# A change to a kernel

A Trainium2 kernel in Tile. Each change is traced through the code before it is run; then its result is given, and at the end why.

## The inputs

From the reference program:

~~~python
D_MODEL = 1024
BATCH = 1
SEQ = 1024
DEPTH = 1
ATTN_HEADS = 8
HEAD_DIM = 64
ATTN_WIDTH = ATTN_HEADS * HEAD_DIM
CONV_WIDTH = D_MODEL - ATTN_WIDTH
CONV_KERNEL = 31
D_FF = 2816
FFN_KERNEL = 3
BLOCK_Q = 128
IN_WIDTH = 3 * ATTN_WIDTH + 2 * CONV_WIDTH
EPS = 1e-6
kernel_name = "hybrid_stickbreak_conformer_convffn"
_drawn_inputs = setup_inputs
def setup_inputs(seed: int = 0) -> dict:
    key = jax.random.key(seed)
    ks = jax.random.split(key, 16)
    f32 = jnp.float32
    out_scale = (2.0 * DEPTH) ** -0.5
    def nrm(k, shape, s):
        return jax.random.normal(k, shape, f32) * s
    return {
        "x": jax.random.normal(ks[0], (BATCH, SEQ, D_MODEL), f32),
        "norm1_g": 1.0 + nrm(ks[1], (DEPTH, D_MODEL), 0.02),
        "w_in": nrm(ks[2], (DEPTH, D_MODEL, IN_WIDTH), D_MODEL ** -0.5),
        "q_norm_g": 1.0 + nrm(ks[3], (DEPTH, HEAD_DIM), 0.02),
        "k_norm_g": 1.0 + nrm(ks[4], (DEPTH, HEAD_DIM), 0.02),
        "conv_dw_w": nrm(ks[5], (DEPTH, CONV_KERNEL, CONV_WIDTH), CONV_KERNEL ** -0.5),
        "conv_dw_b": nrm(ks[6], (DEPTH, CONV_WIDTH), 0.01),
        "conv_ln_g": 1.0 + nrm(ks[7], (DEPTH, CONV_WIDTH), 0.02),
        "conv_ln_b": nrm(ks[8], (DEPTH, CONV_WIDTH), 0.01),
        "w_out": nrm(ks[9], (DEPTH, D_MODEL, D_MODEL), D_MODEL ** -0.5 * out_scale),
        "norm2_g": 1.0 + nrm(ks[10], (DEPTH, D_MODEL), 0.02),
        "w_up": nrm(ks[11], (DEPTH, D_MODEL, 2 * D_FF), D_MODEL ** -0.5),
        "ffn_dw_w": nrm(ks[12], (DEPTH, FFN_KERNEL, D_FF), FFN_KERNEL ** -0.5),
        "ffn_dw_b": nrm(ks[13], (DEPTH, D_FF), 0.01),
        "w_down": nrm(ks[14], (DEPTH, D_FF, D_MODEL), D_FF ** -0.5 * out_scale),
    }
def setup_inputs(seed=0):
    import zlib
    import numpy as np
    out = dict(_drawn_inputs(seed))
    spreads = {}
    factors = {'norm1_g': 5.309,
     'q_norm_g': 8.0,
     'k_norm_g': 8.0,
     'conv_dw_b': 8.0,
     'conv_ln_g': 22.666,
     'conv_ln_b': 46.503,
     'norm2_g': 5.506,
     'ffn_dw_b': 32.201}
    for name, (base, spread) in spreads.items():
        noise = np.random.default_rng([zlib.crc32(name.encode()), seed]).standard_normal(out[name].shape)
        drawn = base * np.exp(spread * noise) if base else spread * noise
        out[name] = __import__('jax').numpy.asarray(drawn.astype(out[name].dtype))
    for name, factor in factors.items():
        out[name] = (out[name] * factor).astype(out[name].dtype)
    return out
~~~

## The kernel

This version passes the check below.

~~~python
from contextlib import ExitStack, contextmanager
import concourse.bass as bass
import concourse.tile as tile
from concourse import mybir
from concourse._compat import with_exitstack
from concourse.masks import make_identity
F32 = mybir.dt.float32
F32R = mybir.dt.float32r
BF16 = mybir.dt.bfloat16
AF = mybir.ActivationFunctionType
ALU = mybir.AluOpType
AX = mybir.AxisListType
PSUM = bass.MemoryType.PSUM
P = 128
S = 1024
D = 1024
NT = S // P
ND = D // P
H = 8
DH = 64
CW = 512
KC = 31
DFF = 2816
NF = DFF // P
KF = 3
EPS = 1e-6
BIG = 1e30
CHUNKS = [2, 3, 3, 3, 3, 3, 3, 2]
LATE = 1 << 20
SIDE_TAPS = 10
WR = 1
WL = 10
@with_exitstack
def kernel_body(
    ctx: ExitStack,
    tc: tile.TileContext,
    x: bass.AP,
    norm1_g: bass.AP,
    w_in: bass.AP,
    q_norm_g: bass.AP,
    k_norm_g: bass.AP,
    conv_dw_w: bass.AP,
    conv_dw_b: bass.AP,
    conv_ln_g: bass.AP,
    conv_ln_b: bass.AP,
    w_out: bass.AP,
    norm2_g: bass.AP,
    w_up: bass.AP,
    ffn_dw_w: bass.AP,
    ffn_dw_b: bass.AP,
    w_down: bass.AP,
    out: bass.AP,
):
    nc = tc.nc
    x, out = x[0], out[0]
    w_in, w_out, w_up, w_down = w_in[0], w_out[0], w_up[0], w_down[0]
    x_t = x.rearrange("(t p) d -> t p d", p=P)
    out_t = out.rearrange("(t p) d -> t p d", p=P)
    w_in_k = w_in.rearrange("(k p) n -> p k n", p=P)
    w_up_k = w_up.rearrange("(k p) n -> p k n", p=P)
    ctx.enter_context(nc.allow_low_precision("float32r operands are exact splits of float32"))
    ctx.enter_context(nc.allow_non_contiguous_dma("per-channel parameters"))
    def f32(ap):
        return ap.bitcast(F32)
    @contextmanager
    def late(offset=LATE):
        tc.cur_priority += offset
        yield
        tc.cur_priority -= offset
    cst = ctx.enter_context(tc.tile_pool(name="cst", bufs=1))
    def psum_pools(phase, z, s, o, order="zso"):
        c = ExitStack()
        pools = {n: c.enter_context(tc.tile_pool(name=f"ps{n}{phase}", bufs=b, space=PSUM, reuse_waits="tile"))
                 for n, b in sorted(dict(z=z, s=s, o=o).items(), key=lambda e: order.index(e[0])) if b}
        return c, [pools.get(n) for n in "zso"]
    ps_ctx, (psz, pss, pso) = psum_pools(0, 1, 3, 3)
    dram = ctx.enter_context(tc.tile_pool(name="dram", bufs=1, space=bass.MemoryType.DRAM))
    x_part = [dram.tile([P, D], F32, tag=f"xp{t}", name=f"x_part{t}") for t in range(NT)]
    x2_d = [dram.tile([P, D], F32, tag=f"x2{t}", name=f"x2_d{t}") for t in range(NT)]
    act_d = [dram.tile([P, S], F32, tag=f"act{f}", name=f"act_d{f}") for f in range(NF)]
    def const(shape, dt, name):
        return cst.tile(shape, dt, tag=name, name=name)
    ident = const([P, P], F32, "ident")
    make_identity(nc, ident)
    ident_b = const([P, P], BF16, "ident_b")
    nc.vector.tensor_copy(ident_b, ident)
    ident_r = const([P, P], F32R, "ident_r")
    nc.vector.tensor_copy(ident_r, ident)
    zero_b = const([P, P], BF16, "zero_b")
    nc.vector.memset(zero_b, 0.0)
    mask_b = const([P, P], BF16, "mask_b")
    nc.gpsimd.affine_select(mask_b, zero_b, pattern=[[-1, P]], base=0, channel_multiplier=1,
                            compare_op=ALU.is_gt, fill=-BIG)
    expo = const([P, 16], F32, "expo")
    nc.vector.memset(expo, -0.5)
    cols_a = const([P, P], F32, "cols_a")
    cols_b = const([P, P], F32, "cols_b")
    NC = CW // P
    sizes = [("q", 1), ("k", 1), ("cb", NC), ("lg", NC), ("lb", NC), ("fb", NF), ("fw", KF * NF)]
    at, n_rows = {}, 0
    for name, size in sizes:
        at[name] = n_rows
        n_rows += size
    def load_params():
        rows_a, rows_b = conv_out[:, 3, :P], conv_out[:, 3, P:2 * P]
        for name, src in (("cb", conv_dw_b), ("lg", conv_ln_g), ("lb", conv_ln_b), ("fb", ffn_dw_b)):
            n = src.shape[1] // P
            nc.sync.dma_start(rows_a[at[name]:at[name] + n, :], src[0].rearrange("(r p) -> r p", p=P))
        for name, src in (("q", q_norm_g), ("k", k_norm_g)):
            for j in range(2):
                nc.sync.dma_start(rows_a[at[name]:at[name] + 1, j * DH:(j + 1) * DH], src)
        nc.sync.dma_start(rows_a[at["fw"]:at["fw"] + KF * NF, :], ffn_dw_w[0].rearrange("j (f p) -> (j f) p", p=P))
        nc.sync.dma_start(rows_b[:KC * NC, :], conv_dw_w[0].rearrange("j (c p) -> (j c) p", p=P))
        for rows, cols, n in ((rows_a, cols_a, n_rows), (rows_b, cols_b, KC * NC)):
            pt = pso.tile([P, 512], F32, tag="s", name="params")
            nc.tensor.transpose(pt[:, :n], rows[:n, :], ident[:n, :n])
            nc.vector.tensor_copy(cols[:, :n], pt[:, :n])
    def par(name, i):
        return cols_a[:, at[name] + i:at[name] + i + 1]
    def tap(c, j):
        return cols_b[:, j * NC + c:j * NC + c + 1]
    def rstd(dst, sums, scale):
        nc.gpsimd.tensor_scalar(dst, sums, scale, EPS, op0=ALU.mult, op1=ALU.add)
        nc.gpsimd.tensor_tensor(dst, dst, expo[:, :dst.shape[-1]], op=ALU.pow)
    def split(hi, lo, src):
        nc.scalar.copy(hi, src)
        nc.vector.tensor_tensor(lo, src, f32(hi), op=ALU.subtract)
    def mm3(ps, a_hi, a_lo, b_hi, b_lo, first, last):
        nc.tensor.matmul(ps, a_hi, b_hi, start=first, stop=False)
        nc.tensor.matmul(ps, a_hi, b_lo, start=False, stop=False)
        nc.tensor.matmul(ps, a_lo, b_hi, start=False, stop=last)
    small = ctx.enter_context(tc.tile_pool(name="small", bufs=4))
    mix_ctx = ExitStack()
    mixp = mix_ctx.enter_context(tc.tile_pool(name="mixp", bufs=1, reuse_waits="tile"))
    attn_out = mixp.tile([P, ND // 2, S], F32, tag="attn_out", name="attn_out")
    qkv_ctx = ExitStack()
    qkvp = qkv_ctx.enter_context(tc.tile_pool(name="qkvp", bufs=1, reuse_waits="tile"))
    xs = []
    for tag in ("v0", "k0", "q0", "k1", "q1", "v1"):
        tile_of = qkvp.tile([P, 2, D], F32, tag=tag, name=f"x_{tag}")
        if tag not in ("v0", "k0"):
            xs.append(tile_of)
    convp = qkv_ctx.enter_context(tc.tile_pool(name="convp", bufs=1, reuse_waits="tile"))
    conv_out = convp.tile([P, ND // 2, S], F32, tag="conv_out", name="conv_out")
    in_ctx = ExitStack()
    hp = in_ctx.enter_context(tc.tile_pool(name="hp", bufs=1, side="right", reuse_waits="tile"))
    wp = in_ctx.enter_context(tc.tile_pool(name="wp", bufs=2, side="right", reuse_waits="tile"))
    cp = in_ctx.enter_context(tc.tile_pool(name="cp", bufs=1, side="right", reuse_waits="tile"))
    HS = S // 2
    h_hi, h_lo = [], []
    for n in range(2):
        h_hi.append(hp.tile([P, ND, HS], F32R, tag=f"hh{n}", name=f"h_hi{n}"))
        h_lo.append(hp.tile([P, ND, HS], F32R, tag=f"hl{n}", name=f"h_lo{n}"))
    g1 = attn_out[:, 0, :]
    nc.scalar.dma_start(g1, norm1_g.to_broadcast([P, D]))
    def transposed(hi, lo, src, t):
        for i in range(2):
            pt = pss.tile([P, 4, P], F32, tag="s", name=f"hT{t}_{i}")
            for k in range(4):
                nc.tensor.transpose(pt[:, k, :], src[:, (4 * i + k) * P:(4 * i + k + 1) * P], ident)
            where = (slice(None), slice(4 * i, 4 * i + 4), slice((t % 4) * P, (t % 4 + 1) * P))
            split(hi[t // 4][where], lo[t // 4][where], pt)
    def norm_in(t):
        xt = xs[t // 2][:, t % 2, :]
        sq = small.tile([P, 1], F32, tag="sq", name=f"sq{t}")
        rs = small.tile([P, 1], F32, tag="rs", name=f"rs{t}")
        nc.scalar.activation(attn_out[:, 1 + t % 3, :], xt, AF.Square, accum_out=sq)
        rstd(rs, sq, 1.0 / D)
        nc.vector.scalar_tensor_tensor(xt, xt, rs, g1, op0=ALU.mult, op1=ALU.mult)
        transposed(h_hi, h_lo, xt, t)
    def load_w(pool, src, shape, name, hi_tag="whl", bufs=8, raw_bufs=2):
        raw = pool.tile([P] + shape, F32, tag="raw", name=f"raw_{name}", bufs=raw_bufs)
        nc.sync.dma_start(raw, src)
        hi = pool.tile([P] + shape, F32R, tag=hi_tag, name=f"hi_{name}", bufs=bufs)
        lo = pool.tile([P] + shape, F32R, tag=hi_tag, name=f"lo_{name}", bufs=bufs)
        split(hi, lo, raw)
        return hi, lo
    qkv = {}
    def project(part, blk):
        col = {"q": 0, "k": 512, "v": 1024}[part] + blk * 256
        ws = [load_w(wp, w_in_k[:, 4 * i:4 * i + 4, col:col + 256], [4, 256], f"{part}{blk}_{i}") for i in range(2)]
        dst = qkvp.tile([P, NT, 256], F32, tag=f"{part}{blk}", name=f"{part}{blk}")
        qkv[part, blk] = dst
        for pair in range(NT // 2):
            ps = pso.tile([P, 2, 256], F32, tag="s", name=f"{part}{blk}_{pair}")
            n = pair // 2
            for i in range(2):
                yield
                tok = slice((pair % 2 * 2 + i) * P, (pair % 2 * 2 + i + 1) * P)
                for k in range(ND):
                    hi, lo = ws[k // 4]
                    mm3(ps[:, i, :], h_hi[n][:, k, tok], h_lo[n][:, k, tok], hi[:, k % 4, :], lo[:, k % 4, :],
                        k == 0, k == ND - 1)
            d = dst[:, 2 * pair:2 * pair + 2, :]
            if part == "v":
                nc.scalar.copy(d, ps)
                continue
            sq = small.tile([P, 8], F32, tag="sq", name=f"sq_{part}{blk}_{pair}")
            rs = small.tile([P, 8], F32, tag="rs", name=f"rs_{part}{blk}_{pair}")
            dh = d.rearrange("p t (h d) -> p (t h) d", d=DH)
            ph = ps.rearrange("p t (h d) -> p (t h) d", d=DH)
            for i in range(8):
                nc.scalar.activation(dh[:, i, :], ph[:, i, :], AF.Square, accum_out=sq[:, i:i + 1])
            rstd(rs, sq, 1.0 / DH)
            for i in range(8):
                nc.scalar.activation(dh[:, i, :], ph[:, i, :], AF.Copy, scale=rs[:, i:i + 1])
    def glu(c):
        cpad = cp.tile([P, KC - 1 + S], F32, tag="cpad", name=f"cpad{c}", bufs=4)
        nc.vector.memset(cpad[:, :KC - 1], 0.0)
        body = cpad[:, KC - 1:]
        ws = {}
        for part, base in (("b", 3 * 512 + CW), ("a", 3 * 512)):
            col = base + c * P
            ws[part] = load_w(wp, w_in_k[:, :, col:col + P], [ND, P], f"glu_{part}{c}")
        yield
        for n in range(2):
            cols = slice(n * 512, (n + 1) * 512)
            for part in "ba":
                hi, lo = ws[part]
                ps = pso.tile([P, 512], F32, tag="s", name=f"glu_{part}{c}_{n}")
                for k in range(ND):
                    mm3(ps, hi[:, k, :], lo[:, k, :], h_hi[n][:, k, :], h_lo[n][:, k, :], k == 0, k == ND - 1)
                if part == "b":
                    nc.scalar.activation(body[:, cols], ps, AF.Sigmoid)
                else:
                    nc.vector.tensor_tensor(body[:, cols], ps, body[:, cols], op=ALU.mult)
        acc, own = conv_out[:, c, :], psz.tile([P, S], F32, tag="z", name=f"conv{c}")
        with late():
            nc.vector.tensor_scalar(own, cpad[:, 0:S], tap(c, 0), par("cb", c), op0=ALU.mult, op1=ALU.add)
            for j in range(1, KC):
                src = cpad[:, j:j + S]
                if j < KC - SIDE_TAPS:
                    nc.vector.scalar_tensor_tensor(own, src, tap(c, j), own, op0=ALU.mult, op1=ALU.add)
                elif j == KC - SIDE_TAPS:
                    nc.scalar.activation(acc, src, AF.Copy, scale=tap(c, j))
                else:
                    term = attn_out[:, j % 4, :]
                    nc.scalar.activation(term, src, AF.Copy, scale=tap(c, j))
                    nc.gpsimd.tensor_tensor(acc, acc, term, op=ALU.add)
            nc.vector.tensor_tensor(acc, own, acc, op=ALU.add)
    ys = {}
    def conv_norm(t):
        pt = pss.tile([P, 512], F32, tag="s", name=f"ln{t}")
        for c in range(4):
            nc.tensor.transpose(pt[:, c * P:(c + 1) * P], conv_out[:, c, t * P:(t + 1) * P], ident)
        st = small.tile([P, 6], F32, tag="st", name=f"st{t}")
        mv = small.tile([P, 2], F32, tag="mv", name=f"mv{t}")
        rs = small.tile([P, 1], F32, tag="lr", name=f"lr{t}")
        nc.vector.bn_stats(st, pt)
        nc.vector.bn_aggr(mv, st)
        rstd(rs, mv[:, 1:2], 1.0)
        if t % 2 == 0:
            ys[t // 2] = cp.tile([P, 2, 512], F32, tag="cpad", name=f"y{t}", bufs=4)
        nc.vector.tensor_scalar(ys[t // 2][:, t % 2, :], pt, mv[:, 0:1], rs, op0=ALU.subtract, op1=ALU.mult)
    def conv_swish(n, c):
        pt = pss.tile([P, 512], F32, tag="s", name=f"lnT{n}_{c}")
        for i in range(4):
            nc.tensor.transpose(pt[:, i * P:(i + 1) * P], ys[2 * n + i // 2][:, i % 2, c * P:(c + 1) * P], ident)
        dst = conv_out[:, c, n * 512:(n + 1) * 512]
        sg = cp.tile([P, 512], F32, tag="cpad", name=f"sg{n}_{c}", bufs=4)
        nc.scalar.activation(sg, pt, AF.Sigmoid, scale=par("lg", c), bias=par("lb", c))
        nc.scalar.activation(dst, pt, AF.Identity, scale=par("lg", c), bias=par("lb", c))
        nc.vector.tensor_tensor(dst, dst, sg, op=ALU.mult)
    v0, glu0 = project("v", 0), glu(0)
    warm = const([P, 1], F32, "warm")
    nc.scalar.activation(warm, expo[:, :1], AF.Sigmoid)
    nc.sync.dma_start(xs[0][:, 0, :], x_t[0])
    next(v0)
    for t in range(1, 4):
        nc.sync.dma_start(xs[t // 2][:, t % 2, :], x_t[t])
    for t in range(4):
        norm_in(t)
        next(v0)
    next(glu0)
    for t in range(4, NT):
        nc.sync.dma_start(xs[t // 2][:, t % 2, :], x_t[t])
    load_params()
    qgain = const([P, 1], F32, "qgain")
    nc.vector.tensor_scalar(qgain, par("q", 0), par("k", 0), DH ** -0.5, op0=ALU.mult, op1=ALU.mult)
    for t in range(4, NT):
        norm_in(t)
    for part in [glu0, v0] + [glu(c) for c in range(1, CW // P)]:
        for _ in part:
            pass
    for part, blk in (("k", 0), ("q", 0), ("k", 1), ("q", 1), ("v", 1)):
        if part == "v":
            for n in range(2):
                for i in range(4):
                    conv_norm(4 * n + i)
                for c in range(CW // P):
                    conv_swish(n, c)
        for _ in project(part, blk):
            pass
    in_ctx.close()
    ps_ctx.close()
    ps_ctx, (psz, pss, pso) = psum_pools(1, 2, 3, 2)
    one = ps_ctx.enter_context(tc.tile_pool(name="ps_one", bufs=1, space=PSUM)).tile([P, 1], F32, tag="one", name="one")
    nc.vector.memset(one, 1.0)
    at_ctx = ExitStack()
    ap_ = at_ctx.enter_context(tc.tile_pool(name="attn", bufs=2, side="right", reuse_waits="tile"))
    wo = at_ctx.enter_context(tc.tile_pool(name="wo", bufs=1, side="right", reuse_waits="tile"))
    def load_wo(wo, raws, bufs, k):
        raw = raws.tile([P, D], F32, tag="xt", name=f"rawo{k}", bufs=bufs)
        nc.sync.dma_start(raw, w_out[k * P:(k + 1) * P, :])
        hi = wo.tile([P, D], F32R, tag=f"hi{k % 4}", name=f"hio{k}")
        lo = wo.tile([P, D], F32R, tag=f"lo{k % 4}", name=f"loo{k}")
        split(hi, lo, raw)
        return hi, lo
    def out_proj(pool, bufs, t, src, ws, add):
        tok = slice(t * P, (t + 1) * P)
        parts = {}
        def piece(n, kk):
            cols = slice(n * 512, (n + 1) * 512)
            if not parts:
                parts["hi"] = pool.tile([P, 4, P], F32R, tag="mh", name=f"mh{t}", bufs=bufs)
                parts["lo"] = pool.tile([P, 4, P], F32R, tag="ml", name=f"ml{t}", bufs=bufs)
                split(parts["hi"], parts["lo"], src[:, :, tok])
            if kk == 0:
                parts["ps"] = pso.tile([P, 512], F32, tag="s", name=f"op{t}_{n}")
            for k in (kk, kk + 1):
                mm3(parts["ps"], parts["hi"][:, k, :], parts["lo"][:, k, :], ws[k][0][:, cols], ws[k][1][:, cols],
                    k == 0, k == 3)
            if kk == 2:
                add(n, cols, parts["ps"])
        return [lambda n=n, kk=kk: piece(n, kk) for n in range(2) for kk in (0, 2)]
    w_conv = {}
    def out_proj_conv(t):
        tile_of = {}
        def load():
            tile_of["x"] = ap_.tile([P, D], F32, tag="xt", name=f"xt{t}", bufs=2)
            nc.sync.dma_start(tile_of["x"], x_t[t])
        def add(n, cols, ps):
            xt = tile_of["x"]
            nc.vector.tensor_tensor(xt[:, cols], ps, xt[:, cols], op=ALU.add)
            if n == 1:
                nc.sync.dma_start(x_part[t], xt)
        first, *rest = out_proj(ap_, 1, t, conv_out, w_conv, add)
        return [lambda: (load(), first())] + rest
    n_nb = 4
    nbs = []
    turn = 0
    def token_split(src, name, tag, bufs, e=0):
        t = ap_.tile([P, NT, 2, DH], F32R, tag=tag, name=name, bufs=bufs)
        nc.gpsimd.tensor_scalar(t[:, :, e, :], src, 1.0, 0.0, op0=ALU.mult, op1=ALU.add)
        nc.gpsimd.tensor_tensor(t[:, :, 1 - e, :], src, f32(t[:, :, e, :]), op=ALU.subtract)
        return t
    def prep_k(h):
        blk, c0 = h // 4, (h % 4) * DH
        kst = ap_.tile([P, S], F32R, tag="kst", name=f"kst{h}", bufs=2)
        khl = token_split(qkv["k", blk][:, :, c0:c0 + DH], f"khl{h}", "khl", 1)
        for half in range(2):
            pt = pss.tile([P, 512], F32R, tag="s", name=f"kT{h}_{half}")
            for i in range(4):
                nc.tensor.transpose(pt[:, i * P:(i + 1) * P],
                                    khl[:, 4 * half + i, :, :].rearrange("p a d -> p (a d)"), ident_r)
            nc.vector.tensor_copy(kst[:, half * 512:(half + 1) * 512], f32(pt))
        return kst
    def prep_v(h):
        blk, c0 = h // 4, (h % 4) * DH
        return token_split(qkv["v", blk][:, :, c0:c0 + DH], f"vst{h}", "vst", 2, e=h % 2)
    def prep_q(h, half):
        blk, c0 = h // 4, (h % 4) * DH
        qd = ap_.tile([P, 4, 2, DH], F32, tag="qd", name=f"qd{h}_{half}", bufs=1)
        src = qkv["q", blk][:, 4 * half:4 * half + 4, c0:c0 + DH]
        nc.gpsimd.tensor_scalar(qd, src.unsqueeze(2).to_broadcast([P, 4, 2, DH]), 1.0, 0.0,
                                op0=ALU.mult, op1=ALU.add)
        pt = pss.tile([P, 512], F32, tag="s", name=f"qT{h}_{half}")
        for i in range(4):
            nc.tensor.transpose(pt[:, i * P:(i + 1) * P], qd[:, i, :, :].rearrange("p a d -> p (a d)"), ident)
        qh = ap_.tile([P, 512], F32R, tag="qh", name=f"qh{h}_{half}")
        ql = ap_.tile([P, 512], F32R, tag="ql", name=f"ql{h}_{half}")
        nc.scalar.activation(qh, pt, AF.Identity, scale=qgain)
        nc.vector.scalar_tensor_tensor(ql, pt, qgain, f32(qh), op0=ALU.mult, op1=ALU.subtract)
        return qh, ql
    NG = NT // 2
    n_groups = H * NG
    ksts, vsts, qs, wts, nbq = {}, {}, {}, {}, {}
    po = None
    def prep(i):
        h, g = divmod(i, NG)
        if g == 0:
            ksts[h] = prep_k(h)
        if g % 2 == 0:
            qs[h, g // 2] = prep_q(h, g // 2)
        if g == 0:
            vsts[h] = prep_v(h)
    def scores(i, u):
        nonlocal turn
        h, g = divmod(i, NG)
        tb = 2 * g + u
        w = (tb + 1) * P
        qh, ql = qs[h, g // 2]
        kst = ksts[h]
        tq = slice((tb % 4) * P, (tb % 4 + 1) * P)
        nb = nbs[turn % n_nb]
        turn += 1
        o = S - w
        wt = ap_.tile([P, S], F32, tag="wt", name=f"wt{h}_{tb}", bufs=6)
        wts[i, u], nbq[i, u] = wt, nb
        def half(n):
            c0, c1 = n * 512, min(w, (n + 1) * 512)
            m = max(c1 - c0, 256)
            z = psz.tile([P, 512], F32, tag="z", name=f"z{h}_{tb}_{n}")
            nc.tensor.matmul(z[:, :m], qh[:, tq], kst[:, c0:c0 + m], start=True, stop=False)
            if tb // 4 == n:
                nc.tensor.matmul(z[:, tb * P - c0:w - c0], ident_b, mask_b, start=False, stop=False)
            nc.tensor.matmul(z[:, :m], ql[:, tq], kst[:, c0:c0 + m], start=False, stop=True)
            nc.scalar.activation(nb[:, o + c0:o + c1], z[:, :c1 - c0], AF.Sigmoid, scale=-1.0)
            nc.scalar.activation(wt[:, c0:c1], z[:, :c1 - c0], AF.Sigmoid)
        return [lambda n=n: half(n) for n in range((w + 511) // 512)]
    def weights(i, u):
        w = (2 * (i % NG) + u + 1) * P
        o = S - w
        wt, nb = wts[i, u], nbq[i, u]
        rev = nb[:, S - 1:o - 1:-1] if o else nb[:, S - 1::-1]
        return [lambda: nc.vector.tensor_tensor_scan(rev, rev, one.to_broadcast([P, w]), 1.0, op0=ALU.mult, op1=ALU.bypass),
                lambda: nc.gpsimd.tensor_tensor(wt[:, :w], wt[:, :w], nb[:, o + 1:S + 1], op=ALU.mult)]
    def values(i, sp):
        h, g = divmod(i, NG)
        vst = vsts[h]
        d = {}
        def turned():
            nonlocal po
            if g % 2 == 0 and sp == 0:
                po = pso.tile([P, 2, 256], F32, tag="s", name=f"po{h}_{g}")
            d["po"] = po
            d["pt"] = pt = pss.tile([P, 2, 256], F32, tag="s", name=f"wT{h}_{g}_{sp}")
            for j in range(2):
                sb = 2 * sp + j
                for u in range(2):
                    dst = pt[:, j, u * P:(u + 1) * P]
                    if sb > 2 * g + u:
                        nc.tensor.matmul(dst, zero_b, ident_b, start=True, stop=True)
                    else:
                        nc.tensor.transpose(dst, wts[i, u][:, sb * P:(sb + 1) * P], ident)
        def high():
            d["th"] = ap_.tile([P, 2, 256], F32R, tag="th", name=f"th{h}_{g}_{sp}")
            nc.scalar.copy(d["th"], d["pt"])
        def low():
            d["tl"] = ap_.tile([P, 2, 256], F32R, tag="tl", name=f"tl{h}_{g}_{sp}")
            nc.vector.tensor_tensor(d["tl"], d["pt"], f32(d["th"]), op=ALU.subtract)
        def products():
            for j in range(2):
                sb = 2 * sp + j
                vs = vst[:, sb, :, :].rearrange("p a d -> p (a d)")
                nc.tensor.matmul(d["po"][:, g % 2, :], vs, d["th"][:, j, :], start=sb == 0, stop=False)
                nc.tensor.matmul(d["po"][:, g % 2, :], vs, d["tl"][:, j, :], start=False, stop=sb == 2 * g + 1)
        return [turned, high, low, products]
    def finish(i):
        h, g = divmod(i, NG)
        e = h % 2
        a, b = slice(e * DH, (e + 1) * DH), slice((1 - e) * DH, (2 - e) * DH)
        dst = attn_out[a, h // 2, (g // 2) * 512:(g // 2 + 1) * 512]
        flat = po.rearrange("p a t -> p (a t)")
        nc.scalar.copy(dst, flat[b, :])
        nc.vector.tensor_tensor(dst, flat[a, :], dst, op=ALU.add)
    between = [lambda k=k: w_conv.__setitem__(k, load_wo(wo, ap_, 2, 4 + k)) for k in range(4)]
    for t in range(NT):
        between += out_proj_conv(t)
    n_between = len(between)
    at_value = {"t": (0, 1, 4, 6), "h": (2, 3, 5, 7), "l": (2.1, 3.2, 5.2, 7.1), "p": (3.3, 5.3, 7.2, 7.3)}
    at_score = ((1.5, 2.5), (4.2, 5.1))
    at_weight = ((0.5, 2.6), (4.1, 6.1))
    if True:
        prep(0)
        for i in range(n_nb):
            nbs.append(ap_.tile([P, S + 1], F32, tag=f"nb{i}", name=f"nb{i}", bufs=1))
            nc.vector.memset(nbs[i][:, S:S + 1], 1.0)
        for i in range(-2, n_groups):
            seq = []
            if 0 <= i:
                for sp in range(i % NG + 1):
                    seq += [(at_value[w][sp], f) for w, f in zip("thlp", values(i, sp))]
            if 0 <= i + 1 < n_groups:
                for u in range(2):
                    seq += list(zip(at_weight[u], weights(i + 1, u)))
            if i + 2 < n_groups:
                for u in range(2):
                    seq += list(zip(at_score[u], scores(i + 2, u)))
            for _, f in sorted(seq, key=lambda e: e[0]):
                f()
            if i >= 0 and i % 2 == 1:
                finish(i)
            if i + 3 < n_groups:
                prep(i + 3)
            for _ in range((i + 3) * n_between // (n_groups + 2) - (i + 2) * n_between // (n_groups + 2)):
                between.pop(0)()
    at_ctx.close()
    ps_ctx.close()
    ps_ctx, (psz, pss, pso) = psum_pools(2, 4, 1, 2, "osz")
    qkv_ctx.close()
    up_ctx = ExitStack()
    wu = up_ctx.enter_context(tc.tile_pool(name="wu", bufs=2, side="right", reuse_waits="tile"))
    ffn_ctx = ExitStack()
    ffn = ffn_ctx.enter_context(tc.tile_pool(name="ffn", bufs=1, side="right", reuse_waits="tile"))
    B = {}
    for name in ("11", "21", "T1", "T4", "T3", "T2", "22"):
        B[name] = [ffn.tile([P, 4, HS], F32R, tag=f"{name}{part}", name=f"b{name}{part}") for part in ("h", "l")]
    op_ctx = ExitStack()
    wa = op_ctx.enter_context(tc.tile_pool(name="wa", bufs=1, reuse_waits="tile"))
    op = op_ctx.enter_context(tc.tile_pool(name="op", bufs=1, reuse_waits="tile"))
    g2_row = op.tile([P, D], F32, tag="h2", name="g2_row", bufs=2)
    nc.scalar.dma_start(g2_row, norm2_g[0].rearrange("(o d) -> o d", o=1).to_broadcast([P, D]))
    g2 = pss.tile([P, D], F32, tag="g2", name="g2")
    nc.vector.tensor_copy(g2, g2_row)
    w_attn = [load_wo(wa, wa, 3, k) for k in range(4)]
    x2, tsum = {}, {}
    def load_x(t):
        x2[t] = wa.tile([P, D], F32, tag="xt", name=f"x2_{t}", bufs=3)
        nc.sync.dma_start(x2[t], x_part[t])
    def norm_out(t):
        xt = x2[t]
        sq = small.tile([P, 1], F32, tag="sq", name=f"sq2_{t}")
        rs = small.tile([P, 1], F32, tag="rs", name=f"rs2_{t}")
        h2 = op.tile([P, D], F32, tag="h2", name=f"h2_{t}", bufs=2)
        nc.scalar.activation(h2, xt, AF.Square, accum_out=sq)
        rstd(rs, sq, 1.0 / D)
        nc.vector.scalar_tensor_tensor(h2, xt, rs, g2, op0=ALU.mult, op1=ALU.mult)
        where = (slice(None), slice(None), slice((t % 4) * P, (t % 4 + 1) * P))
        pts = []
        for i in range(2):
            pt = psz.tile([P, 4, P], F32, tag="z", name=f"h2T{t}_{i}")
            for k in range(4):
                nc.tensor.transpose(pt[:, k, :], h2[:, (4 * i + k) * P:(4 * i + k + 1) * P], ident)
            pts.append(pt)
        def both(name, src, lo_engine=nc.vector):
            hi, lo = [part[where] for part in B[name]]
            nc.scalar.copy(hi, src)
            lo_engine.tensor_tensor(lo, src, f32(hi), op=ALU.subtract)
        if t < 4:
            for k, pt in (("1", pts[0]), ("4", pts[1])):
                tsum[k] = op.tile([P, 4, P], F32, tag=f"t{k}", name=f"t{k}_{t}")
                nc.scalar.copy(tsum[k], pt)
            both("11", pts[0])
            both("21", pts[1])
            return
        b12, b22 = pts
        for k in "23":
            tsum[k] = op.tile([P, 4, P], F32, tag=f"t{k}", name=f"t{k}_{t}")
        t1, t2, t3, t4 = [tsum[k] for k in "1234"]
        nc.scalar.copy(t3, b12)
        nc.vector.tensor_tensor(t1, b12, t1, op=ALU.subtract)
        nc.vector.tensor_tensor(t2, b22, t1, op=ALU.subtract)
        nc.vector.tensor_tensor(t3, b22, t3, op=ALU.subtract)
        both("22", b22)
        nc.gpsimd.tensor_tensor(t4, t4, t2, op=ALU.subtract)
        both("T2", t2)
        both("T1", t1)
        both("T3", t3, nc.gpsimd)
        both("T4", t4, nc.gpsimd)
    ORDER = "o0 o1 n0 o4 o2 n4 n1 o5 n5 w n2 o6 o3 n6 n3 o7 n7".split()
    def load_up(f):
        raws = []
        for b in (0, DFF):
            raw = (fp if f % 2 else wu).tile([P, ND, P], F32, tag="raw", name=f"rawu{f}_{b}", bufs=2)
            nc.sync.dma_start(raw, w_up_k[:, :, b + f * P:b + (f + 1) * P])
            raws.append(raw)
        return raws
    def sums_up(f, raws):
        A = {}
        def both(name, src):
            right = name == "11"
            t = (wu if right else fp).tile([P, 2, 4, P], F32R, tag="w", name=f"a{name}_{f}", bufs=WR if right else WL)
            A[name] = (t[:, 0], t[:, 1])
            split(*A[name], src)
        (a11, a12), (a21, a22) = [(raw[:, :4, :], raw[:, 4:, :]) for raw in raws]
        s1 = fp.tile([P, 4, P], F32, tag="s1", name=f"s1_{f}")
        tt = nc.vector.tensor_tensor
        with late(-LATE if f == 0 else 0):
            both("11", a11)
            both("12", a12)
        tt(s1, a21, a22, op=ALU.add)
        tt(a21, a11, a21, op=ALU.subtract)
        tt(a11, s1, a11, op=ALU.subtract)
        both("S2", a11)
        both("S1", s1)
        both("S3", a21)
        tt(a12, a12, a11, op=ALU.subtract)
        both("S4", a12)
        both("22", a22)
        return A
    def out_proj_attn(t):
        def add(n, cols, ps):
            nc.vector.tensor_tensor(x2[t][:, cols], ps, x2[t][:, cols], op=ALU.add)
        load_x(t)
        for f in out_proj(op, 1, t, attn_out, w_attn, add):
            f()
        nc.sync.dma_start(x2_d[t], x2[t])
    raw_next = None
    for step in ORDER:
        if step[0] == "w":
            raw_next = load_up(0)
        else:
            (out_proj_attn if step[0] == "o" else norm_out)(int(step[1]))
    op_ctx.close()
    mix_ctx.close()
    fp_ctx = ExitStack()
    fp = fp_ctx.enter_context(tc.tile_pool(name="fp", bufs=2, reuse_waits="tile"))
    def up(f, A):
        def product(a, b):
            ps = (pso.tile([P, 512], F32, tag="s", name=f"u{f}_{a}") if a in ("11", "12") else
                  psz.tile([P, 512], F32, tag="z", name=f"u{f}_{a}"))
            (ah, al), (bh, bl) = A[a], B[b]
            for k in range(4):
                mm3(ps, ah[:, k, :], al[:, k, :], bh[:, k, :], bl[:, k, :], k == 0, k == 3)
            return ps
        tt = nc.vector.tensor_tensor
        g = fp.tile([P, S], F32, tag="g", name=f"g{f}")
        v = fp.tile([P, S], F32, tag="v", name=f"v{f}")
        y = fp.tile([P, S], F32, tag="y", name=f"y{f}")
        g0, g1, v0, v1 = g[:, :HS], g[:, HS:], v[:, :HS], v[:, HS:]
        nc.scalar.copy(v0, product("11", "11"))
        tt(g0, product("12", "21"), v0, op=ALU.add)
        tt(g1, product("S2", "T2"), v0, op=ALU.add)
        tt(v0, product("S3", "T3"), g1, op=ALU.add)
        p5 = product("S1", "T1")
        tt(g1, p5, g1, op=ALU.add)
        tt(v1, p5, v0, op=ALU.add)
        tt(g1, product("S4", "22"), g1, op=ALU.add)
        tt(v0, product("22", "T4"), v0, op=ALU.add)
        nc.scalar.activation(y, g, AF.Identity, scale=par("fw", (KF - 1) * NF + f), bias=par("fb", f))
        for j in range(1, KF):
            nc.vector.scalar_tensor_tensor(y[:, j:], g[:, :S - j], par("fw", (KF - 1 - j) * NF + f), y[:, j:],
                                           op0=ALU.mult, op1=ALU.add)
        nc.scalar.activation(y, y, AF.Silu)
        tt(y, v, y, op=ALU.mult)
        nc.sync.dma_start(act_d[f], y)
    A = sums_up(0, raw_next)
    for f in range(NF):
        if f + 1 < NF:
            raw_next = load_up(f + 1)
        up(f, A)
        if f + 1 < NF:
            A = sums_up(f + 1, raw_next)
    n_split = 0
    def load_split(pool, bufs, src, name):
        nonlocal n_split
        raw = (wu, fp)[n_split % 2].tile([P, D], F32, tag="raw", name=f"raw_{name}", bufs=2)
        n_split += 1
        nc.sync.dma_start(raw, src)
        hi = pool.tile([P, D], F32R, tag="w", name=f"hi_{name}", bufs=bufs)
        lo = pool.tile([P, D], F32R, tag="w", name=f"lo_{name}", bufs=bufs)
        split(hi, lo, raw)
        return hi, lo
    def load_chunk(f0, n, pool, bufs):
        return [(load_split(pool, bufs, w_down[f * P:(f + 1) * P, :], f"wd{f}"),
                 load_split(pool, bufs, act_d[f], f"act{f}")) for f in range(f0, f0 + n)]
    chunk = load_chunk(0, CHUNKS[0], fp, WL)
    ffn_ctx.close()
    dn = up_ctx.enter_context(tc.tile_pool(name="dn", bufs=1, side="right", reuse_waits="tile"))
    acc = [fp.tile([P, D], F32, tag="gvy"[t % 3], name=f"acc{t}") if t < 6 else
           dn.tile([P, D], F32, tag=f"acc{t}", name=f"acc{t}") for t in range(NT)]
    f0 = 0
    for i, n in enumerate(CHUNKS):
        nxt = load_chunk(f0 + n, CHUNKS[i + 1], dn, 26) if i + 1 < len(CHUNKS) else None
        for t in range(NT):
            tok = slice(t * P, (t + 1) * P)
            if i == 0:
                nc.sync.dma_start(acc[t], x2_d[t])
            for half in range(2):
                cols = slice(half * 512, (half + 1) * 512)
                ps = psz.tile([P, 512], F32, tag="z", name=f"dn{i}_{t}_{half}")
                for j, ((wh, wl), (ah, al)) in enumerate(chunk):
                    mm3(ps, ah[:, tok], al[:, tok], wh[:, cols], wl[:, cols], j == 0, j == n - 1)
                nc.vector.tensor_tensor(acc[t][:, cols], ps, acc[t][:, cols], op=ALU.add)
            if i == len(CHUNKS) - 1:
                nc.sync.dma_start(out_t[t], acc[t])
        chunk = nxt
        f0 += n
    up_ctx.close()
    fp_ctx.close()
    ps_ctx.close()
_INS = ['x', 'norm1_g', 'w_in', 'q_norm_g', 'k_norm_g', 'conv_dw_w', 'conv_dw_b', 'conv_ln_g', 'conv_ln_b',
        'w_out', 'norm2_g', 'w_up', 'ffn_dw_w', 'ffn_dw_b', 'w_down']
_OUTS = [((1, 1024, 1024), 'float32')]
def kernel(**inputs):
    import numpy as _np
    import concourse.bacc as _bacc
    import concourse.tile as _tile
    from concourse import mybir as _mybir
    from concourse.bass_utils import run_bass_kernel_spmd as _run
    nc = _bacc.Bacc("TRN2", target_bir_lowering=False, num_devices=1)
    arrays, args = {}, []
    for name in _INS:
        a = _np.ascontiguousarray(inputs[name])
        arrays[f"in_{name}_dram"] = a
        args.append(nc.dram_tensor(f"in_{name}_dram", a.shape, _mybir.dt.from_np(a.dtype), kind="ExternalInput").ap())
    for i, (shape, dtype) in enumerate(_OUTS):
        dt = _mybir.dt.from_np(_np.dtype(dtype))
        args.append(nc.dram_tensor(f"out_{i}_dram", shape, dt, kind="ExternalOutput").ap())
    with _tile.TileContext(nc, schedule_with_timeline_sim=True) as tc:
        kernel_body(tc, *args)
    r = _run(nc, [arrays], core_ids=[0])
    got = tuple(r.results[0][f"out_{i}_dram"] for i in range(len(_OUTS)))
    return got[0]
~~~

## The check

Each version is built for the chip and then run in the instruction-level simulator with its race detector on. The run must end, and the outputs must be finite and agree with the reference within bounds. A version can fail by a data race, a semaphore race, a deadlock, NaN or inf, wrong values, a read of memory that it has not written, or a refusal by the build. The simulator fills memory that was never written with NaN and refuses most reads of bytes that still belong to an earlier tile. Tile gives a tile its slot at its first write; tiles of one tag take their slots in the order in which the code first writes them, while other ready work may be reordered; a deadlock over slots is found when the kernel is built. The race detector takes semaphore waits and drains, with what follows from them, as order. Queue order serves between TensorE's matmuls and transposes, except in the row-tile case below; on another engine it does not order a compute instruction's write after an earlier compute instruction's read, whatever the distance. It also counts as data races, when nothing orders them, two engines on one PSUM bank and 32-partition quadrant, reads included; two matmuls from different row tiles of one tiling mode into one bank and quadrant; and two Pool instructions in which different Q7 cores both read or both write the same 16 partitions, the cores being counted from each operand's start partition. A wait on an engine's compute instruction covers its earlier compute instructions. Most reads of SBUF or PSUM bytes last written under another tensor's name are refused, padding included.

## Change 1, to the kernel above

~~~diff
--- before.py
+++ after.py
@@ -28,8 +28,6 @@
 CHUNKS = [2, 3, 3, 3, 3, 3, 3, 2]
 LATE = 1 << 20
 SIDE_TAPS = 10
-WR = 1
-WL = 10
 @with_exitstack
 def kernel_body(
     ctx: ExitStack,
@@ -283,7 +281,7 @@
         for _ in part:
             pass
     for part, blk in (("k", 0), ("q", 0), ("k", 1), ("q", 1), ("v", 1)):
-        if part == "v":
+        if (part, blk) == ("q", 1):
             for n in range(2):
                 for i in range(4):
                     conv_norm(4 * n + i)
@@ -293,11 +291,14 @@
             pass
     in_ctx.close()
     ps_ctx.close()
-    ps_ctx, (psz, pss, pso) = psum_pools(1, 2, 3, 2)
-    one = ps_ctx.enter_context(tc.tile_pool(name="ps_one", bufs=1, space=PSUM)).tile([P, 1], F32, tag="one", name="one")
+    ps_ctx, (psz, pss, pso) = psum_pools(1, 2, 4, 2)
+    one = const([P, 1], F32, "one")
     nc.vector.memset(one, 1.0)
     at_ctx = ExitStack()
     ap_ = at_ctx.enter_context(tc.tile_pool(name="attn", bufs=2, side="right", reuse_waits="tile"))
+    for tag, words, bufs in (("wt", S, 6), ("m", S, 1), ("khl", S, 1), ("kst", S, 2), ("qd", 512, 1), ("qh", 512, 2),
+                             ("ql", 512, 2), ("vst", S, 2)):
+        ap_.tile([P, words], F32, tag=tag, name=f"place_{tag}", bufs=bufs)
     wo = at_ctx.enter_context(tc.tile_pool(name="wo", bufs=1, side="right", reuse_waits="tile"))
     def load_wo(wo, raws, bufs, k):
         raw = raws.tile([P, D], F32, tag="xt", name=f"rawo{k}", bufs=bufs)
@@ -312,8 +313,8 @@
         def piece(n, kk):
             cols = slice(n * 512, (n + 1) * 512)
             if not parts:
-                parts["hi"] = pool.tile([P, 4, P], F32R, tag="mh", name=f"mh{t}", bufs=bufs)
-                parts["lo"] = pool.tile([P, 4, P], F32R, tag="ml", name=f"ml{t}", bufs=bufs)
+                m = pool.tile([P, 2, 4, P], F32R, tag="m", name=f"m{t}", bufs=bufs)
+                parts["hi"], parts["lo"] = m[:, 0], m[:, 1]
                 split(parts["hi"], parts["lo"], src[:, :, tok])
             if kk == 0:
                 parts["ps"] = pso.tile([P, 512], F32, tag="s", name=f"op{t}_{n}")
@@ -487,7 +488,7 @@
                 between.pop(0)()
     at_ctx.close()
     ps_ctx.close()
-    ps_ctx, (psz, pss, pso) = psum_pools(2, 4, 1, 2, "osz")
+    ps_ctx, (psz, pss, pso) = psum_pools(2, 6, 0, 2, "ozs")
     qkv_ctx.close()
     up_ctx = ExitStack()
     wu = up_ctx.enter_context(tc.tile_pool(name="wu", bufs=2, side="right", reuse_waits="tile"))
@@ -497,16 +498,18 @@
     for name in ("11", "21", "T1", "T4", "T3", "T2", "22"):
         B[name] = [ffn.tile([P, 4, HS], F32R, tag=f"{name}{part}", name=f"b{name}{part}") for part in ("h", "l")]
     op_ctx = ExitStack()
-    wa = op_ctx.enter_context(tc.tile_pool(name="wa", bufs=1, reuse_waits="tile"))
     op = op_ctx.enter_context(tc.tile_pool(name="op", bufs=1, reuse_waits="tile"))
+    wa_ctx = ExitStack()
+    wa = wa_ctx.enter_context(tc.tile_pool(name="wa", bufs=1, reuse_waits="tile"))
     g2_row = op.tile([P, D], F32, tag="h2", name="g2_row", bufs=2)
     nc.scalar.dma_start(g2_row, norm2_g[0].rearrange("(o d) -> o d", o=1).to_broadcast([P, D]))
-    g2 = pss.tile([P, D], F32, tag="g2", name="g2")
-    nc.vector.tensor_copy(g2, g2_row)
-    w_attn = [load_wo(wa, wa, 3, k) for k in range(4)]
+    g2 = [psz.tile([P, 512], F32, tag="z", name=f"g2_{i}") for i in range(2)]
+    for i in range(2):
+        nc.vector.tensor_copy(g2[i], g2_row[:, i * 512:(i + 1) * 512])
+    w_attn = [load_wo(wa, op, 3, k) for k in range(4)]
     x2, tsum = {}, {}
     def load_x(t):
-        x2[t] = wa.tile([P, D], F32, tag="xt", name=f"x2_{t}", bufs=3)
+        x2[t] = op.tile([P, D], F32, tag="xt", name=f"x2_{t}", bufs=3)
         nc.sync.dma_start(x2[t], x_part[t])
     def norm_out(t):
         xt = x2[t]
@@ -515,7 +518,9 @@
         h2 = op.tile([P, D], F32, tag="h2", name=f"h2_{t}", bufs=2)
         nc.scalar.activation(h2, xt, AF.Square, accum_out=sq)
         rstd(rs, sq, 1.0 / D)
-        nc.vector.scalar_tensor_tensor(h2, xt, rs, g2, op0=ALU.mult, op1=ALU.mult)
+        for i in range(2):
+            cols = slice(i * 512, (i + 1) * 512)
+            nc.vector.scalar_tensor_tensor(h2[:, cols], xt[:, cols], rs, g2[i], op0=ALU.mult, op1=ALU.mult)
         where = (slice(None), slice(None), slice((t % 4) * P, (t % 4 + 1) * P))
         pts = []
         for i in range(2):
@@ -548,23 +553,24 @@
         both("T1", t1)
         both("T3", t3, nc.gpsimd)
         both("T4", t4, nc.gpsimd)
-    ORDER = "o0 o1 n0 o4 o2 n4 n1 o5 n5 w n2 o6 o3 n6 n3 o7 n7".split()
+    ORDER = "o0 o1 n0 o4 o2 n4 n1 o5 n5 w n2 o3 o6 n6 n3 o7 c n7 u".split()
     def load_up(f):
         raws = []
         for b in (0, DFF):
-            raw = (fp if f % 2 else wu).tile([P, ND, P], F32, tag="raw", name=f"rawu{f}_{b}", bufs=2)
+            raw = (op.tile([P, ND, P], F32, tag="xt", name=f"rawu{f}_{b}", bufs=3) if f % 2 else
+                   wu.tile([P, ND, P], F32, tag="raw", name=f"rawu{f}_{b}", bufs=2))
             nc.sync.dma_start(raw, w_up_k[:, :, b + f * P:b + (f + 1) * P])
             raws.append(raw)
         return raws
     def sums_up(f, raws):
         A = {}
         def both(name, src):
-            right = name == "11"
-            t = (wu if right else fp).tile([P, 2, 4, P], F32R, tag="w", name=f"a{name}_{f}", bufs=WR if right else WL)
+            pool, tag, bufs = {"11": (wu, "w", 1), "22": (op, "m", 1)}.get(name, (fp, "w", 8))
+            t = pool.tile([P, 2, 4, P], F32R, tag=tag, name=f"a{name}_{f}", bufs=bufs)
             A[name] = (t[:, 0], t[:, 1])
             split(*A[name], src)
         (a11, a12), (a21, a22) = [(raw[:, :4, :], raw[:, 4:, :]) for raw in raws]
-        s1 = fp.tile([P, 4, P], F32, tag="s1", name=f"s1_{f}")
+        s1 = op.tile([P, 4, P], F32, tag=f"t{f % 2 + 1}", name=f"s1_{f}")
         tt = nc.vector.tensor_tensor
         with late(-LATE if f == 0 else 0):
             both("11", a11)
@@ -579,6 +585,7 @@
         both("S4", a12)
         both("22", a22)
         return A
+    raw_next, A, fp = None, None, None
     def out_proj_attn(t):
         def add(n, cols, ps):
             nc.vector.tensor_tensor(x2[t][:, cols], ps, x2[t][:, cols], op=ALU.add)
@@ -586,16 +593,16 @@
         for f in out_proj(op, 1, t, attn_out, w_attn, add):
             f()
         nc.sync.dma_start(x2_d[t], x2[t])
-    raw_next = None
     for step in ORDER:
         if step[0] == "w":
             raw_next = load_up(0)
+        elif step[0] == "c":
+            wa_ctx.close()
+            fp = op_ctx.enter_context(tc.tile_pool(name="fp", bufs=2, reuse_waits="tile"))
+        elif step[0] == "u":
+            A = sums_up(0, raw_next)
         else:
             (out_proj_attn if step[0] == "o" else norm_out)(int(step[1]))
-    op_ctx.close()
-    mix_ctx.close()
-    fp_ctx = ExitStack()
-    fp = fp_ctx.enter_context(tc.tile_pool(name="fp", bufs=2, reuse_waits="tile"))
     def up(f, A):
         def product(a, b):
             ps = (pso.tile([P, 512], F32, tag="s", name=f"u{f}_{a}") if a in ("11", "12") else
@@ -605,9 +612,8 @@
                 mm3(ps, ah[:, k, :], al[:, k, :], bh[:, k, :], bl[:, k, :], k == 0, k == 3)
             return ps
         tt = nc.vector.tensor_tensor
-        g = fp.tile([P, S], F32, tag="g", name=f"g{f}")
-        v = fp.tile([P, S], F32, tag="v", name=f"v{f}")
-        y = fp.tile([P, S], F32, tag="y", name=f"y{f}")
+        g, v = gv[:, f % 2, :], gv[:, 2 + f % 2, :]
+        y = op.tile([P, S], F32, tag="h2", name=f"y{f}", bufs=2)
         g0, g1, v0, v1 = g[:, :HS], g[:, HS:], v[:, :HS], v[:, HS:]
         nc.scalar.copy(v0, product("11", "11"))
         tt(g0, product("12", "21"), v0, op=ALU.add)
@@ -625,7 +631,7 @@
         nc.scalar.activation(y, y, AF.Silu)
         tt(y, v, y, op=ALU.mult)
         nc.sync.dma_start(act_d[f], y)
-    A = sums_up(0, raw_next)
+    gv = mixp.tile([P, 4, S], F32, tag="attn_out", name="gv")
     for f in range(NF):
         if f + 1 < NF:
             raw_next = load_up(f + 1)
@@ -635,7 +641,8 @@
     n_split = 0
     def load_split(pool, bufs, src, name):
         nonlocal n_split
-        raw = (wu, fp)[n_split % 2].tile([P, D], F32, tag="raw", name=f"raw_{name}", bufs=2)
+        pool_raw, tag, n = ((wu, "raw", 2), (op, "xt", 3))[n_split % 2]
+        raw = pool_raw.tile([P, D], F32, tag=tag, name=f"raw_{name}", bufs=n)
         n_split += 1
         nc.sync.dma_start(raw, src)
         hi = pool.tile([P, D], F32R, tag="w", name=f"hi_{name}", bufs=bufs)
@@ -645,11 +652,12 @@
     def load_chunk(f0, n, pool, bufs):
         return [(load_split(pool, bufs, w_down[f * P:(f + 1) * P, :], f"wd{f}"),
                  load_split(pool, bufs, act_d[f], f"act{f}")) for f in range(f0, f0 + n)]
-    chunk = load_chunk(0, CHUNKS[0], fp, WL)
+    chunk = load_chunk(0, CHUNKS[0], fp, 8)
     ffn_ctx.close()
     dn = up_ctx.enter_context(tc.tile_pool(name="dn", bufs=1, side="right", reuse_waits="tile"))
-    acc = [fp.tile([P, D], F32, tag="gvy"[t % 3], name=f"acc{t}") if t < 6 else
-           dn.tile([P, D], F32, tag=f"acc{t}", name=f"acc{t}") for t in range(NT)]
+    acc = ([gv[:, 0, :], gv[:, 2, :], op.tile([P, D], F32, tag="h2", name="acc2", bufs=2)] +
+           [dn.tile([P, D], F32, tag=f"acc{t}", name=f"acc{t}") for t in (3, 4)] +
+           [gv[:, 1, :], gv[:, 3, :], op.tile([P, D], F32, tag="h2", name="acc7", bufs=2)])
     f0 = 0
     for i, n in enumerate(CHUNKS):
         nxt = load_chunk(f0 + n, CHUNKS[i + 1], dn, 26) if i + 1 < len(CHUNKS) else None
@@ -668,7 +676,8 @@
         chunk = nxt
         f0 += n
     up_ctx.close()
-    fp_ctx.close()
+    op_ctx.close()
+    mix_ctx.close()
     ps_ctx.close()
 _INS = ['x', 'norm1_g', 'w_in', 'q_norm_g', 'k_norm_g', 'conv_dw_w', 'conv_dw_b', 'conv_ln_g', 'conv_ln_b',
         'w_out', 'norm2_g', 'w_up', 'ffn_dw_w', 'ffn_dw_b', 'w_down']
~~~

### Trace

1. The hunks, in order.
 - `WR`, `WL` removed.
 - conv_norm/conv_swish move from before ("v",1) to before ("q",1): `cpad`, pss and conv_out.
 - Phase 1 PSUM becomes 2+4+2, and `one` moves to the SBUF pool `cst`.
 - `place_*` tiles are named in `ap_`.
 - `mh`/`ml` merge into tag `m`.
 - Phase 2 PSUM becomes z=6, s=0, o=2.
 - `op` opens under `wa`; raws and x2 use op `xt`; g2 becomes two z tiles, and its use is halved.
 - ORDER gains `c` and `u` and swaps o3 with o6.
 - load_up, sums_up, up, load_split and acc use the op, gv and fp slots.
 - The closes at the end are regrouped.

2. Moved convolution norm. Do its inputs exist? Every glu generator is drained in the `[glu0, v0] + ...` loop before the first project call, so all of conv_out has been traced. `y` and `sg` still use `cpad` with bufs=4 and the same shapes. project("q",1) touches only wp, pso and its own q1 slot, whose x tile was last read by norm_in. conv_out's next reader is out_proj_conv. The tracked reads and writes cover the move.

3. PSUM in phase 1. Banks: 2+4+2 = 8, and `one` no longer needs a bank. In the scan, `rev` and `one` are both SBUF inputs starting at partition 0, so the same quadrant; the Trainium skill's Vector engine page ties its hang to inputs in different quadrants. `nc.vector.memset(one, 1.0)` writes the tile under its own name before any scan reads it. `const` was already called late, for `warm` and `qgain`.

4. The `place_*` tiles are never written. Does each hold a slot for ever? A slot comes at first write, so none is taken. Only tag sizes and order are affected:
 - wt 1024 words;
 - m 2·4·128 = 1024;
 - khl and vst 8·2·64 = 1024;
 - kst 1024;
 - qd 4·2·64 = 512;
 - qh and ql 512.
 All match, as do the buf counts, counting the pool default of 2 for qh and ql.

5. Tag `m` in out_proj: `m[:, 0]` and `m[:, 1]` are [P,4,P], the shape of `src[:, :, tok]`. bufs=1 makes m(t+1) wait for t's last products, which are traced earlier. No cycle.

6. Phase 2 PSUM: `if b` drops s, leaving 2+6 = 8 banks. Is pss still used? Its only phase 2 use was g2, now in psz. g2_0 and g2_1 live until norm_out(7), leaving four z slots; norm_out takes two. Could the seventh z tile be tied to g2_0's slot? Slots come from a pool of free ones, not a fixed rotation, so h2T tiles recycle the other four. n7 frees the last g2 readers, and up then sees all six. Each half multiply has one PSUM tensor, [P,512], with xt in SBUF: legal.

7. Tag `xt` in op, bufs=3: raws 0..3 are freed by their splits. Then x0, x1, n0 frees x0, x4, x2, n4 and n1 free two, x5, n5, n2, x3, x6, n6, n3, x7, n7. At most three are live: {x1,x4,x2}, later {x3,x6}. `tsum` pairs 0/4, 1/5, 2/6, 3/7 survive the o3/o6 swap, which leaves the n order alone.

8. `c` comes after o7, the last user of w_attn, so wa may close; fp opens above op, keeping the left stack LIFO. n7 uses only op, psz and ffn. `u` comes after `c`, so fp is not None in sums_up; raw_next was set at `w` from wu. `late(-LATE)` raises only the priority of the f=0 splits; their slots still wait for wa's release.

9. Space, first with wa:
 - op: h2 8 + xt 12 + m 4 + t1..t4 8 = 32 KiB;
 - wa: 8·4 = 32;
 - mixp 16;
 - wu 8+4 = 12;
 - ffn 14·8 = 112.
 Total 204 KiB = 208896 B. cst: ident 512, ident_b 256, ident_r 512, zero_b 256, mask_b 256, expo 64, cols 1024, and three small ones at 32 B = 96, so 2976. small: 5 tags·4·32 = 640. The sum is 212512, against about 212,800. The old arrangement had 20+44 = 64 for op and wa too, so only `one` is added. It fits by about 300 B.

10. Later spaces. fp w 8·4 = 32 takes wa's 32. dn: 26·4 + 2·4 = 112 takes ffn's 112. Attention: left 80 KiB; ap_ 74 KiB plus nb 4·4128 = 16512; wo 32. That is 190464+16512+3616 = 210592 B, below the limit.

11. sums_up and up. fp `w` gets five tiles per f (12, S2, S1, S3, S4). With eight slots, f+1's fourth waits for up(f), traced before it; the same holds for a11 (bufs 1) and a22 in `m`. s1 alternates t1 and t2, shape [P,4,P]; n7's t1 readers precede s1_0. Odd raws take two of the three xt slots; f=3's follow sums_up(1). No wait points at later code.

12. gv takes the attn_out slot, same [P,4,S], bufs=1. All attn_out readers end at o7, traced before gv's first write. f=0 uses rows 0 and 2, f=1 rows 1 and 3, f=2 rows 0 and 2 again, after f=0's reads through access history. Each f writes v0, g0, g1, v1 before `g` and `v` are read whole. y in `h2` is [P,1024], two bufs, freed by its DMA.

13. Down projection. Chunk 0: 2 f·4 = 8 tiles, exactly the 8 of fp `w`. dn holds 12+12 = 24 of 26. acc0,1,5,6 are gv rows 0,2,1,3, distinct; acc2 and acc7 take the two h2 slots after y20 and y21; acc3 and acc4 are in dn. Each is filled from x2_d[t] before its add, under the same name, and f=21's reads of rows 1 and 3 are tracked before acc5 and acc6. The closes run dn/wu, then fp/op, then mixp: LIFO on each side.

14. Weighing. The riskiest accesses are the long-lived g2 tiles inside the rotating `z` tag, closed by allocation from the free pool, and the margin of about 300 B, closed by the sum in step 9. The shared `gv` tile is closed by tracked dependencies. No fault was found; the forecast is a pass.

Verdict before the run: it passes the check (chance of passing: 86 in 100).

### Result

The version passed the check.

## Why change 1 passed

A near version deadlocked:

~~~text
DeadlockException: Deadlock detected!
Tile lo_act1_8890 (needed by I-8892, InstTensorTensor from kernel.py::127) is waiting for a slot of tag 'w' of pool 'fp' (bufs=7); all of that tag's slots are held by hi_act0_8877, hi_act1_8889, hi_wd0_8871, hi_wd1_8883, lo_act0_8878, lo_wd0_8872, lo_wd1_8884.
Tile dn0_2_0_8976 (needed by I-8977, InstMatmult from kernel.py::129) is waiting for a slot of tag 'z' of pool 'psz2' (bufs=4); all of that tag's slots are held by dn0_0_0_8942, dn0_0_1_8950, dn0_1_0_8959, dn0_1_1_8967.
[cut]
~~~

From that version to this one (the hunks that bear on the fault; 13 others are left out):

~~~diff
--- before.py
+++ after.py
@@ -29,6 +29,4 @@
 LATE = 1 << 20
 SIDE_TAPS = 10
-WR = 1
-WL = 7
 @with_exitstack
 def kernel_body(
@@ -560,10 +566,10 @@
         A = {}
         def both(name, src):
-            right = name == "11"
-            t = (wu if right else fp).tile([P, 2, 4, P], F32R, tag="w", name=f"a{name}_{f}", bufs=WR if right else WL)
+            pool, tag, bufs = {"11": (wu, "w", 1), "22": (op, "m", 1)}.get(name, (fp, "w", 8))
+            t = pool.tile([P, 2, 4, P], F32R, tag=tag, name=f"a{name}_{f}", bufs=bufs)
             A[name] = (t[:, 0], t[:, 1])
             split(*A[name], src)
         (a11, a12), (a21, a22) = [(raw[:, :4, :], raw[:, 4:, :]) for raw in raws]
-        s1 = fp.tile([P, 4, P], F32, tag="s1", name=f"s1_{f}")
+        s1 = op.tile([P, 4, P], F32, tag=f"t{f % 2 + 1}", name=f"s1_{f}")
         tt = nc.vector.tensor_tensor
         with late(-LATE if f == 0 else 0):
@@ -646,9 +653,10 @@
         return [(load_split(pool, bufs, w_down[f * P:(f + 1) * P, :], f"wd{f}"),
                  load_split(pool, bufs, act_d[f], f"act{f}")) for f in range(f0, f0 + n)]
-    chunk = load_chunk(0, CHUNKS[0], fp, WL)
+    chunk = load_chunk(0, CHUNKS[0], fp, 8)
     ffn_ctx.close()
     dn = up_ctx.enter_context(tc.tile_pool(name="dn", bufs=1, side="right", reuse_waits="tile"))
-    acc = [fp.tile([P, D], F32, tag="gvy"[t % 3], name=f"acc{t}") if t < 6 else
-           dn.tile([P, D], F32, tag=f"acc{t}", name=f"acc{t}") for t in range(NT)]
+    acc = ([gv[:, 0, :], gv[:, 2, :], op.tile([P, D], F32, tag="h2", name="acc2", bufs=2)] +
+           [dn.tile([P, D], F32, tag=f"acc{t}", name=f"acc{t}") for t in (3, 4)] +
+           [gv[:, 1, :], gv[:, 3, :], op.tile([P, D], F32, tag="h2", name="acc7", bufs=2)])
     f0 = 0
     for i, n in enumerate(CHUNKS):
~~~

The easiest place to break is `chunk = load_chunk(0, CHUNKS[0], fp, 8)`. `CHUNKS[0]` is 2, and each f makes hi and lo for both `wd` and `act`, so 2·2·2 = 8 tiles of tag `w` are live together. Every half of every token block t reads all eight, so none is released until the last block's matmuls. This version gives the tag 8 bufs, an exact fit.

The near version had `WL = 7`. Its message shows the eighth tile, `lo_act1_8890`, waiting while `hi_wd0`, `lo_wd0`, `hi_act0`, `lo_act0`, `hi_wd1`, `lo_wd1` and `hi_act1` hold all seven slots. The four `dn0_0_*` and `dn0_1_*` PSUM tiles are likely stuck behind it, because their j = 1 terms read that lo tile; the `z` line is then a consequence. The rule that simultaneously live tiles must not exceed a tag's bufs comes from the message and the stated check.

The same 8 serves `sums_up`, whose fp tag takes five tiles per f (12, S2, S1, S3, S4). The fourth of f+1 waits only for `up(f)`, which is traced earlier. From chunk 1 on the splits use `dn` with 26 slots, against a peak of 12 + 12 = 24. The passing kernel before the change had `WL = 10`, also at least 8.

On a chip. No chip run of this version is shown, and a pass in the simulator leaves that open.

The trace in hindsight. The forecast was right. Step 13 decided it: "2 f·4 = 8 tiles, exactly the 8 of fp `w`", the count that the near version missed by one. Step 11 closed the same tag for the up projection.

Step 8 is false in "n7 uses only op, psz and ffn": `norm_out` also takes `sq` and `rs` from `small` and reads `ident` from `cst`. Both pools stay open, so its conclusion about closing wa stands. Step 8 is also too broad in "their slots still wait for wa's release": that can hold for the f=0 `12` tile in `fp`, but the `11` tile is in `wu`, whose space is not wa's. Step 2 has two false phrases. The loop that drains the glu generators does not come before the first project call: `project("v", 0)` was called and partly run earlier. And `project("q", 1)` does not touch only wp, pso and its own slot: it also takes `sq` and `rs` from `small`, and reads `expo` from `cst` and `h_hi` and `h_lo` from `hp`. Neither changes its conclusion, since all of conv_out is traced before the moved block and those pools are open there. The sums of steps 9 and 10 recount to 212512 and 210592 bytes.

The pass settles for the build that the sum with its margin of about 300 bytes fits, that the long-lived g2 tiles in tag `z` cause no slot deadlock, and that the nesting of op, wa and fp is accepted. No step rested on left-out lines.

To carry over. When a change trims or moves a pool tag's bufs, count the tiles of that tag that one consumer loop keeps live together, hi and lo of both operands included, and compare the count with bufs at every pool the loader is given.
